# A change to a kernel

A Trainium2 kernel in Tile. Each change is traced through the code before it is run; then its result is given, and at the end why.

## The inputs

From the reference program:

~~~python
D_MODEL = 1024
BATCH = 1
SEQ = 1024
DEPTH = 1
GRID_W = 64
CTX_LEN = 256
LRU_WIDTH = 1024
LRU_HEADS = 8
LRU_HEAD_DIM = LRU_WIDTH // LRU_HEADS
LRU_C = 8.0
CONV_WIDTH = 4
CONV_PAD_LEFT = 2
CONV_PAD_RIGHT = CONV_WIDTH - 1 - CONV_PAD_LEFT
FOURIER_WIDTH = 512
FOURIER_GROUPS = 4
FOURIER_GROUP_DIM = FOURIER_WIDTH // FOURIER_GROUPS
N_BRANCHES = 2
IN_COLS = 2 * LRU_WIDTH + FOURIER_WIDTH + N_BRANCHES * D_MODEL
D_FF = 4 * D_MODEL
N_MOD = 6
EPS = 1e-6
POS_MAX_PERIOD = 10000.0
kernel_name = "hybrid_rglru_fnet_dit_block"
_drawn_inputs = setup_inputs
def setup_inputs(seed: int = 0) -> dict:
    key = jax.random.key(seed)
    ks = jax.random.split(key, 24)
    f32 = jnp.float32
    nrm = lambda k, shape, fan_in: jax.random.normal(k, shape, f32) * (fan_in ** -0.5)
    u = jax.random.uniform(ks[12], (DEPTH, 2, LRU_WIDTH), f32, minval=0.9, maxval=0.999)
    s = u ** (1.0 / LRU_C)
    lam = jnp.log(s) - jnp.log1p(-s)
    return {
        "x": jax.random.normal(ks[0], (BATCH, SEQ, D_MODEL), f32),
        "c": jax.random.normal(ks[1], (BATCH, D_MODEL), f32),
        "ctx": jax.random.normal(ks[2], (BATCH, CTX_LEN, D_MODEL), f32),
        "c_ctx": jax.random.normal(ks[3], (D_MODEL,), f32),
        "w_mod": nrm(ks[4], (DEPTH, D_MODEL, N_MOD * D_MODEL), D_MODEL),
        "b_mod": 0.01 * jax.random.normal(ks[5], (DEPTH, N_MOD * D_MODEL), f32),
        "g_mix": 1.0 + 0.05 * jax.random.normal(ks[6], (DEPTH, D_MODEL), f32),
        "w_in": nrm(ks[7], (DEPTH, D_MODEL, IN_COLS), D_MODEL),
        "conv_w": nrm(ks[8], (DEPTH, CONV_WIDTH, LRU_WIDTH), CONV_WIDTH),
        "conv_b": 0.01 * jax.random.normal(ks[9], (DEPTH, LRU_WIDTH), f32),
        "w_a": nrm(ks[10], (DEPTH, 2, LRU_HEADS, LRU_HEAD_DIM, LRU_HEAD_DIM), LRU_HEAD_DIM),
        "b_a": 0.01 * jax.random.normal(ks[11], (DEPTH, 2, LRU_WIDTH), f32),
        "w_x": nrm(ks[13], (DEPTH, 2, LRU_HEADS, LRU_HEAD_DIM, LRU_HEAD_DIM), LRU_HEAD_DIM),
        "b_x": 0.01 * jax.random.normal(ks[14], (DEPTH, 2, LRU_WIDTH), f32),
        "lam": lam,
        "w_lru_out": nrm(ks[15], (DEPTH, LRU_WIDTH, D_MODEL), LRU_WIDTH),
        "w_f_out": nrm(ks[16], (DEPTH, FOURIER_WIDTH, D_MODEL), FOURIER_WIDTH),
        "w_out": nrm(ks[17], (DEPTH, D_MODEL, D_MODEL), D_MODEL),
        "g_mlp": 1.0 + 0.05 * jax.random.normal(ks[18], (DEPTH, D_MODEL), f32),
        "w1": nrm(ks[19], (DEPTH, D_MODEL, D_FF), D_MODEL),
        "w2": nrm(ks[20], (DEPTH, D_FF, D_MODEL), D_FF),
        "g_final": 1.0 + 0.05 * jax.random.normal(ks[21], (D_MODEL,), f32),
    }
def setup_inputs(seed=0):
    import zlib
    import numpy as np
    out = dict(_drawn_inputs(seed))
    spreads = {}
    factors = {'conv_b': 4.135, 'b_a': 55.934, 'b_x': 22.208}
    for name, (base, spread) in spreads.items():
        noise = np.random.default_rng([zlib.crc32(name.encode()), seed]).standard_normal(out[name].shape)
        drawn = base * np.exp(spread * noise) if base else spread * noise
        out[name] = __import__('jax').numpy.asarray(drawn.astype(out[name].dtype))
    for name, factor in factors.items():
        out[name] = (out[name] * factor).astype(out[name].dtype)
    return out
~~~

## The kernel

This version passes the check below. Parts that the changes do not touch are left out, as marked.

~~~python
import math
from contextlib import ExitStack, contextmanager
import numpy as np
import concourse.bass as bass
import concourse.tile as tile
from concourse import mybir
from concourse._compat import with_exitstack
from concourse.masks import make_identity
F32 = mybir.dt.float32
F32R = mybir.dt.float32r
BF16 = mybir.dt.bfloat16
I32 = mybir.dt.int32
AF = mybir.ActivationFunctionType
ALU = mybir.AluOpType
P = 128
D = 1024
T = 1024
TC = 256
TL = T + TC
KT = 8
FF = 4096
HB = 512
NK = 258
PAGE = 1032
EPS = 1e-6
PRIO = 600
GC0 = math.sqrt(2.0 / math.pi)
GC1 = GC0 * 0.044715
V_C, V_CC, V_GMIX, V_GMLP, V_CW, V_CB, V_BA, V_BX, V_LAM = 0, 8, 16, 24, 32, 64, 72, 88, 104
V_SH1, V_SC1, V_SH2, V_SC2 = 120, 128, 136, 144
NV = 152
WIN_UY, WIN_UF, WIN_GA, WIN_GB = 8, 16, 20, 28
def f32(ap):
    return ap.bitcast(F32)
@with_exitstack
def block_kernel(es: ExitStack, tc: tile.TileContext, a, out):
    nc = tc.nc
    V, S, PE, G = nc.vector, nc.scalar, nc.tensor, nc.gpsimd
    dma = nc.sync.dma_start
    const = es.enter_context(tc.tile_pool(name="const", bufs=1))
    wp = es.enter_context(tc.tile_pool(name="wp", bufs=4))
    sm = es.enter_context(tc.tile_pool(name="sm", bufs=4))
    pg = es.enter_context(tc.tile_pool(name="pg", bufs=24))
    pools = {}
    def psum_pool(name, bufs):
        if "open" in pools:
            pools["open"].__exit__(None, None, None)
        pools["open"] = tc.tile_pool(name=name, bufs=bufs, space=bass.MemoryType.PSUM, reuse_waits="tile")
        pools["psum"] = pools["open"].__enter__()
    psum_pool("psum", 3)
    es.callback(lambda: pools["open"].__exit__(None, None, None))
    dram = es.enter_context(tc.tile_pool(name="dram", bufs=1, space=bass.MemoryType.DRAM))
    uid = [0]
    def nm(s):
        uid[0] += 1
        return f"{s}_{uid[0]}"
    def page(shape, dt=F32, pool=None, tag="s"):
        return (pool or pg).tile(shape, dt, tag=tag, name=nm("pg"))
    def mm_ps():
        return pools["psum"].tile([P, 1024], F32, tag="mm", name=nm("mm"))
    def sm_ps():
        return pools["psum"].tile([P, HB], F32, tag="sm", name=nm("smp"), bufs=2)
    def bank():
        return pools["psum"].tile([P, HB], F32, tag="bk", name=nm("bk"))
    def wr_tile():
        return wp.tile([P, 1024], F32, tag="wr", name=nm("wr"))
    def tiny(w, dt=F32):
        return sm.tile([P, 32], dt, tag="tiny", name=nm("tiny"), bufs=12)[:, 0:w]
    def split(src, hi, lo):
        return S.activation(hi, src, AF.Copy), V.tensor_tensor(lo, src, f32(hi), ALU.subtract)
    @contextmanager
    def after(*ops):
        with ExitStack() as st:
            for o in ops:
                st.enter_context(tc.issue_after(o.ins))
            yield
    class Stream:
        def __init__(self, items):
            self.items, self.raw, self.done, self.i = items, [], [], 0
        def take(self, prio=PRIO):
            if prio is not None:
                with tc.high_priority(offset=prio):
                    self.ahead()
            w = self.done[self.i]
            self.done[self.i] = None
            self.i += 1
            return w
        def ahead(self, split_to=None, load_to=None):
# ... lines 89 to 93 left out
            while len(self.done) < min(self.i + 3 if split_to is None else split_to, len(self.items)):
                j = len(self.done)
                r, shape = self.raw[j], self.items[j][1]
                h, l = (wp.tile([P, 1024], F32R, tag=t, name=nm(t), bufs=n)[:, 0:shape[1] * shape[2]]
# ... lines 98 to 114 left out
    def passes(w, x):
        return ((w[0], x[0]), (w[0], x[1]), (w[1], x[0]))
    ident = const.tile([P, P], F32, name="ident")
    make_identity(nc, ident)
    ones = const.tile([P, 1], F32, name="ones")
    V.memset(ones, 1.0)
    eps = const.tile([P, 1], F32, name="eps")
    V.memset(eps, EPS)
    pv = const.tile([P, NV], F32, name="pv")
    half = const.tile([P, 48], F32, name="half")
    def col(i, t=pv):
        return t[:, i:i + 1]
# ... lines 127 to 138 left out
        t2 = tiny(16)
# ... lines 140 to 143 left out
    silu = const.tile([P, 16], F32, name="silu")
    gb = const.tile([P, 16], F32, name="gb")
    lneg = const.tile([P, 16], F32, name="lneg")
    lhalf = const.tile([P, 16], F32, name="lhalf")
    def prep_lam():
        lam = pv[:, V_LAM:V_LAM + 16]
        ab, z, d, s2, acc = tiny(16), tiny(16), tiny(16), tiny(16), tiny(16)
        V.scalar_tensor_tensor(ab, lam, -1.0, lam, ALU.mult, ALU.max)
        S.activation(z, ab, AF.Exp, scale=-1.0)
# ... lines 153 to 164 left out
        V.tensor_scalar(lhalf, acc, -2.0, None, ALU.mult)
    def rstd(ss):
        r = tiny(ss.shape[1])
        S.activation(r, ss, AF.Sqrt, scale=1.0 / D, bias=eps)
        V.reciprocal(r, r)
        return r
    def square_sum(src, dst):
        j = sm.tile([P, 1024], BF16, tag="jk", name=nm("jk"), bufs=2)
        S.activation(j[:, 0:src.shape[1]], src, AF.Square, accum_out=dst)
    ga_d = dram.tile([KT, P, T], F32, name="ga_d")
    z_d = dram.tile([KT, P, T], F32, name="z_d")
    gt_d = dram.tile([2, D], F32, name="gt_d")
    gyb_d = dram.tile([KT, P, T], F32, name="gyb_d")
    x2_d = dram.tile([KT, P, D], F32, name="x2_d")
    act_d = dram.tile([FF // P, P, T], F32, name="act_d")
    mod = const.tile([P, 64], F32, name="mod")
    M_SH1, M_GS1, M_SHC, M_GSC, M_SH2, M_GS2 = 0, 8, 16, 24, 32, 40
    gacc, nacc = const.tile([P, D], F32, name="gacc"), [0]
    def gemv_load(kp, new):
        wm = [new([P, 2, 4 * P]) for _ in range(4)]
        for i in range(4):
            dma(wm[i], a["wm0"][kp, :, 2 * i:2 * i + 2, :])
        return wm
    def gemv_acc(wm, which, acc=None, ks=range(KT)):
        if acc is None:
            acc = gacc[:, 4 * P * (nacc[0] % 2):4 * P * (nacc[0] % 2 + 1)]
            nacc[0] += 1
        for k in ks:
            sc = col(8 * which + k, silu)
            w = wm[k // 2][:, k % 2, :]
            if k == 0:
                V.tensor_scalar(acc, w, sc, None, ALU.mult)
            else:
                V.scalar_tensor_tensor(acc, w, sc, acc, ALU.mult, ALU.add)
        return acc
    def gemv_cols(kp, which, acc, ps=None):
        ps = sm_ps() if ps is None else ps
        for j in range(4):
            PE.matmul(ps[:, j:j + 1], acc[:, P * j:P * (j + 1)], ones, start=True, stop=True)
        b, kt = (M_SH1, M_SHC)[which] + 2 * kp, 2 * kp
        d = mod[:, b + 8:b + 10]
        V.tensor_tensor(mod[:, b:b + 2], ps[:, 0:4:2], pv[:, V_SH1 + kt:V_SH1 + kt + 2], ALU.add)
        V.tensor_tensor(d, ps[:, 1:4:2], pv[:, V_GMIX + kt:V_GMIX + kt + 2], ALU.mult)
        V.tensor_tensor(d, d, gb[:, kt:kt + 2], ALU.add)
    class Gemvs:
        def __init__(self):
            self.order, self.k, self.acc = [1, 2, 0, 3], 0, gacc
        def steps(self, n, last=None):
            if self.k == KT:
                self.reduce()
            with after(*([last] if last else [])):
                for k in range(self.k, self.k + n):
                    w = wr_tile()
                    dma(w, a["wm1"][k, :, self.order[0] * D:(self.order[0] + 1) * D])
                    if k == 0:
                        V.tensor_scalar(self.acc, w, col(k, silu), None, ALU.mult)
                    else:
                        V.scalar_tensor_tensor(self.acc, w, col(k, silu), self.acc, ALU.mult, ALU.add)
                    self.k = k + 1
        def reduce(self):
            c0 = self.order.pop(0)
            self.k = 0
            if c0 in (0, 3):
                self.rows(c0 // 3)
            else:
                self.cols(c0)
        def rows(self, i):
            br = wr_tile()
            dma(br[0:1], a["brow"][i:i + 1])
            for h in range(2):
                s = slice(h * HB, (h + 1) * HB)
                ps = sm_ps()
                PE.matmul(ps[0:1], ones, self.acc[:, s], start=True, stop=True)
                V.tensor_tensor(br[0:1, s], br[0:1, s], ps[0:1], ALU.add)
            dma(gt_d[i:i + 1], br[0:1])
        def cols(self, c0):
            ps = sm_ps()
            for k in range(KT):
                PE.matmul(ps[:, k:k + 1], self.acc[:, k * P:(k + 1) * P], ones, start=True, stop=True)
            if c0 == 1:
                V.tensor_tensor(mod[:, M_SH2:M_SH2 + 8], ps[:, 0:8], pv[:, V_SH2:V_SH2 + 8], ALU.add)
            else:
                d = mod[:, M_GS2:M_GS2 + 8]
                V.tensor_tensor(d, ps[:, 0:8], pv[:, V_GMLP:V_GMLP + 8], ALU.mult)
                V.tensor_tensor(d, d, gb[:, 8:16], ALU.add)
# ... lines 250 to 252 left out
    a64 = const.tile([P, 2, 2, NK], F32R, tag="gt", name="a64")
    def lat_mm(ps, w, k):
        for i, (l, r) in enumerate(passes(w, hT[k])):
            for h in range(2):
                PE.matmul(ps[:, h * HB:(h + 1) * HB], l[:, k, :], r[:, h * HB:(h + 1) * HB],
                          start=k == 0 and i == 0, stop=k == KT - 1 and i == 2)
    def mm_lat(prio=PRIO):
        w = weights.take(prio)
        ps = mm_ps()
        for k in range(KT):
            lat_mm(ps, w, k)
        return ps
    with tc.tile_pool(name="xp", bufs=16, reuse_waits="tile") as xp:
        def xpage(shape, dt=F32):
            return page(shape, dt, xp, "x")
# ... lines 268 to 291 left out
        def add_pos(i):
            V.tensor_tensor(xs[i][:, 0:HB], xs[i][:, 0:HB], pos[i], ALU.add)
            V.tensor_tensor(xs[i][:, HB:D], xs[i][:, HB:D], ec2, ALU.add)
            square_sum(xs[i], ss[:, i:i + 1])
            rs.append(tiny(1))
            S.activation(rs[i], ss[:, i:i + 1], AF.Sqrt, scale=1.0 / D, bias=eps)
        def normalise(i):
            V.reciprocal(rs[i], rs[i])
            if i % 2 == 0 or i == KT - 1:
                S.activation(xs[i], xs[i], AF.Copy, scale=rs[i])
            else:
                V.tensor_scalar(xs[i], xs[i], rs[i], None, ALU.mult)
        def transposed(kt):
            pss = [sm_ps() for _ in range(2)]
            for h in range(2):
                for i in range(4):
                    PE.transpose(pss[h][:, i * P:(i + 1) * P], xs[4 * h + i][:, kt * P:(kt + 1) * P], ident)
            return pss
        def modulate(kt, pss, between=None):
            hf = xpage([P, T])
            for h in range(2):
                s = slice(h * HB, (h + 1) * HB)
                S.activation(hf[:, s], pss[h], AF.Identity, scale=col(M_GS1 + kt, mod), bias=col(M_SH1 + kt, mod))
                if between:
                    split(hf[:, s], *(t[:, s] for t in hT[kt]))
                    between(h)
            if not between:
                split(hf, *hT[kt])
# ... lines 320 to 343 left out
            def uf_mm(kt, gs=range(3)):
                for g in gs:
                    lat_mm(psf[g], wuf[g], kt)
# ... lines 347 to 366 left out
        def merge_gate(m, new=xpage):
            ps = mm_lat()
            g = new([P, T])
            S.activation(g, ps, AF.Tanh, scale=0.5)
            dma(ga_d[m], g)
        dcs = sm.tile([P, 130], F32, tag="dcs", name="dcs", bufs=1)
        dma(dcs, a["dcs"])
        dch = sm.tile([P, 130], F32R, tag="dch", name="dch", bufs=1)
        dcl = sm.tile([P, 130], F32R, tag="dcl", name="dcl", bufs=1)
        split(dcs, dch, dcl)
        tab = []
        def load_tab(i):
            r = page([P, 2, 2, NK], F32, xp, "x")
            dma(r, a["tab"][i])
            h, l = page([P, 2, 2, NK], F32R, xp, "x"), page([P, 2, 2, NK], F32R, xp, "x")
            split(r, h, l)
            tab.append((h, l, r))
        e256 = sm.tile([P, 2, 2], F32, tag="e256", name="e256", bufs=1)
        pq = [[page([P, 4, 256], F32R, xp, "x") for _ in range(2)] for _ in range(2)]
        p64 = sm.tile([P, 4, 4], F32, tag="p64", name="p64", bufs=1)
        def fourier_in(psu):
            u = xpage([P, T])
            S.activation(u, psu, AF.Copy)
            return u
# ... lines 391 to 421 left out
        def load_ctx():
            sc_ = tiny(2)
            for i in range(2):
                xt = xpage([P, D])
                dma(xt, a["ctx"][i * P:(i + 1) * P])
                square_sum(xt, sc_[:, i:i + 1])
                xcn.append(xt)
            r = rstd(sc_)
            for i in range(2):
                S.activation(xcn[i], xcn[i], AF.Copy, scale=r[:, i:i + 1])
        def ctx_in(kt):
            ps = sm_ps()
            for i in range(2):
                PE.transpose(ps[:, i * P:(i + 1) * P], xcn[i][:, kt * P:(kt + 1) * P], ident)
            hf = sm.tile([P, TC], F32, tag="jk", name=nm("hfc"), bufs=2)
            S.activation(hf, ps[:, 0:TC], AF.Identity, scale=col(M_GSC + kt, mod), bias=col(M_SHC + kt, mod))
            split(hf, hC[kt // 4][0][:, kt % 4, :], hC[kt // 4][1][:, kt % 4, :])
# ... lines 439 to 462 left out
        es256 = sm.tile([P, 3], F32, tag="es256", name="es256", bufs=1)
        V.tensor_copy(es256[:, 0:2], pse[:, 0:2])
        V.tensor_copy(es256[0:4, 2:3], pse[0:4, 2:3])
        ps = mm_ps()
# ... lines 467 to 495 left out
    with tc.tile_pool(name="lp", bufs=14, reuse_waits="tile") as lp:
        def lt(dt=F32, n=TL):
            return lp.tile([P, n], dt, tag="l" if n == TL else "t", name=nm("l"), bufs=12 if n == TL else 2)
        def conv(hd):
            w = weights.take()
            ps, pc = mm_ps(), sm_ps()
            for k in range(KT):
                lat_mm(ps, w, k)
                for i, (l, r) in enumerate(passes(w, hC[k // 4])):
                    PE.matmul(pc[:, 0:TC], l[:, k, :], r[:, k % 4, :],
                              start=k == 0 and i == 0, stop=k == KT - 1 and i == 2)
            with tc.high_priority(offset=150):
                return conv_out(hd, ps, pc)
        def conv_out(hd, ps, pc):
            xc = lt()
            for src, o0, n in ((ps, 0, T), (pc, T, TC)):
                dst = xc[:, o0:o0 + n]
                S.activation(dst, src[:, 0:n], AF.Identity, scale=col(V_CW + 16 + hd), bias=col(V_CB + hd))
                for k, d0, d1, s0 in ((0, 2, n, 0), (1, 1, n, 0), (3, 0, n - 1, 1)):
                    V.scalar_tensor_tensor(dst[:, d0:d1], src[:, s0:s0 + d1 - d0], col(V_CW + 8 * k + hd),
                                           dst[:, d0:d1], ALU.mult, ALU.add)
            xh, xl = lt(F32R), lt(F32R)
            split(xc, xh, xl)
            return xc, xh, xl
# ... lines 520 to 563 left out
        def gelu_out(hd, y):
            ps = mm_lat(PRIO if hd + 1 < KT else None)
            t = lt(n=T)
            S.activation(t, ps, AF.Square, scale=math.sqrt(GC1))
            V.scalar_tensor_tensor(t, t, GC0, ps, ALU.add, ALU.mult)
            S.activation(t, t, AF.Tanh)
            V.scalar_tensor_tensor(t, t, 1.0, ps, ALU.add, ALU.mult)
            V.scalar_tensor_tensor(t, t, 0.5, y, ALU.mult, ALU.mult)
            if hd + 1 < KT:
                dma(z_d[hd], t)
            return t
        def fourier_out(m):
# ... lines 576 to 597 left out
            U, W = uv
# ... lines 599 to 624 left out
        def load_z(k):
            hi, lo = page([P, T], F32R), page([P, T], F32R)
            r = wr_tile()
            dma(r, z_d[k])
            split(r, hi, lo)
            return hi, lo
# ... lines 631 to 644 left out
        hi, lo = page([P, T], F32R), page([P, T], F32R)
        split(t, hi, lo)
        zlast = (hi, lo)
    with tc.tile_pool(name="yp", bufs=17, reuse_waits="tile") as yp:
        def ypage(shape, dt=F32):
            return page(shape, dt, yp, "y")
        z += [load_z(k) for k in range(4, KT - 1)]
        z.append(zlast)
        gt = const.tile([P, D], F32, tag="gt", name="gt1")
        dma(gt, gt_d[0].partition_broadcast(P))
        def load_split(src, hi, lo, gate=None):
            r = wr_tile()[:, 0:src.shape[1]]
            dma(r, src)
            if gate is not None:
                V.tensor_tensor(r, r, gate, ALU.mult)
            split(r, hi, lo)
        def load_wo(dh, k):
            s = slice(dh * HB, (dh + 1) * HB)
            t = (page if dh else ypage)([P, 2, HB], F32R)
            load_split(a["w_out"][k * P:(k + 1) * P, s], t[:, 0], t[:, 1])
            return t
        merged, wo = [], [[], []]
        def merge_mm(ps, w, k0, k1):
            for k in range(k0, k1):
                for i, (l, r) in enumerate(passes(w, z[k])):
                    for h in range(2):
                        PE.matmul(ps[:, h * HB:(h + 1) * HB], l[:, k, :], r[:, h * HB:(h + 1) * HB],
                                  start=k == 0 and i == 0, stop=k == KT - 1 and i == 2)
        def merge_out(m, ps):
            gm, gy = (wr_tile() for _ in range(2))
            dma(gm, ga_d[m])
            dma(gy, gyb_d[m])
            V.scalar_tensor_tensor(gm, gm, 1.0, ps, ALU.add, ALU.mult)
            V.tensor_tensor(gy, gy, gm, ALU.add)
            pool = page if m < 4 else ypage
            merged.append([pool([P, 2, HB], F32R) for _ in range(2)])
            for h, t in enumerate(merged[m]):
                src = gy[:, h * HB:(h + 1) * HB]
                S.activation(t[:, 0], src, AF.Copy, scale=0.5)
                V.scalar_tensor_tensor(t[:, 1], src, 0.5, f32(t[:, 0]), ALU.mult, ALU.subtract)
        pss, ws = [mm_ps() for _ in range(2)], [weights.take() for _ in range(2)]
        for k0, k1 in ((0, 4), (4, 8)):
            for ps, w in zip(pss, ws):
                merge_mm(ps, w, k0, k1)
        for m in range(KT):
            if m >= 2:
                pss.append(mm_ps())
                merge_mm(pss[m], weights.take(), 0, KT)
            merge_out(m, pss[m])
            if m >= 4:
                wo[0] += [load_wo(0, 2 * (m - 4) + k) for k in range(2)]
        x2 = [page([P, D]) for _ in range(KT)]
        h2 = [[None] * KT for _ in range(2)]
        ss2 = tiny(8)
        xn = [None] * KT
        def norm_tile(i):
            square_sum(x2[i], ss2[:, i:i + 1])
            r = rstd(ss2[:, i:i + 1])
            xn[i] = ypage([P, D])
            V.tensor_scalar(xn[i], x2[i], r, None, ALU.mult)
            dma(x2_d[i], x2[i])
        def norm_block(kt, h, dst, on_vector, ps):
            for i in range(4):
                PE.transpose(ps[:, i * P:(i + 1) * P], xn[4 * h + i][:, kt * P:(kt + 1) * P], ident)
            if on_vector:
                V.tensor_scalar(dst, ps, col(M_GS2 + kt, mod), col(M_SH2 + kt, mod), ALU.mult, ALU.add)
            else:
                S.activation(dst, ps, AF.Identity, scale=col(M_GS2 + kt, mod), bias=col(M_SH2 + kt, mod))
        hf, tb = [], {n: [None] * 4 for n in ("b11", "b21", "b22", "t1", "t2", "t3", "t4")}
        def norm_half0():
            for k in range(4):
                hf.append(page([P, 2, HB]))
                for j in range(2):
                    norm_block(k + 4 * j, 0, hf[k][:, j], j == 1, sm_ps())
                    t = ypage([P, 2, HB], F32R)
                    split(hf[k][:, j], t[:, 0], t[:, 1])
                    tb[("b11", "b21")[j]][k] = (t[:, 0], t[:, 1])
        def half1_sums(k):
            g, t12, t34 = ypage([P, 2, HB]), *(wr_tile().rearrange("p (a b) -> p a b", b=HB) for _ in range(2))
            for j in range(2):
                norm_block(k + 4 * j, 1, g[:, j], False, bank())
            b11, b21, b12, b22 = hf[k][:, 0], hf[k][:, 1], g[:, 0], g[:, 1]
            G.tensor_tensor(t34[:, 0], b22, b12, ALU.subtract)
            V.tensor_tensor(t12[:, 0], b12, b11, ALU.subtract)
            V.tensor_tensor(t12[:, 1], b22, t12[:, 0], ALU.subtract)
            G.tensor_tensor(t34[:, 1], b21, t12[:, 1], ALU.subtract)
            return b22, t12, t34
        def half1_split(k, b22, t12, t34):
            t = page([P, 2, HB], F32R)
            split(b22, t[:, 0], t[:, 1])
            tb["b22"][k] = (t[:, 0], t[:, 1])
            for src, names in ((t12, ("t1", "t2")), (t34, ("t3", "t4"))):
                hi, lo = page([P, 2, HB], F32R), page([P, 2, HB], F32R)
                split(src, hi, lo)
                for j, n in enumerate(names):
                    tb[n][k] = (hi[:, j], lo[:, j])
        def out_mm(ps, dh, i, k0, k1):
            for k in range(k0, k1):
                m = [merged[k][i // 4][:, j, i % 4 * P:(i % 4 + 1) * P] for j in range(2)]
                for j, (l, r) in enumerate(passes(m, (wo[dh][k][:, 0], wo[dh][k][:, 1]))):
                    PE.matmul(ps, l, r, start=k == 0 and j == 0, stop=k == KT - 1 and j == 2)
        NE = 4
        class Pair:
            def __init__(self, n):
                self.n, self.w, self.f2 = n, {}, None
            def load(self):
                self.r = [wr_tile() for _ in range(2)]
                for j, r in enumerate(self.r):
                    dma(r, a["w1"][2 * self.n + j])
            def early_load(self):
                self.r0 = page([P, 2 * HB])
                dma(self.r0, a["w1"][2 * self.n])
            def early_top(self, new):
                self.put(self.r0, ("a11", "a12"), new([P, 2 * HB], F32R), new([P, 2 * HB], F32R))
            def put(self, src, names, hi, lo):
                split(src, hi, lo)
                for j, n in enumerate(names):
                    self.w[n] = tuple(t[:, j * HB:(j + 1) * HB] for t in (hi, lo))
            def hl(self):
                return tuple(wp.tile([P, 1024], F32R, tag=t, name=nm(t), bufs=3) for t in ("wh", "wl"))
            def top(self):
                self.put(self.r[0], ("a11", "a12"), *self.hl())
            def sums13(self):
                self.x = [(ypage if self.n else page)([P, 2 * HB]) for _ in range(2)]
                (a11, a12), (a21, a22) = ([r[:, j * HB:(j + 1) * HB] for j in range(2)] for r in self.r)
                self.q = a11, a12, a21, a22
                V.tensor_tensor(self.x[0][:, 0:HB], a21, a22, ALU.add)
                V.tensor_tensor(self.x[1][:, 0:HB], a11, a21, ALU.subtract)
            def sums24(self):
                a11, a12, a21, a22 = self.q
                V.tensor_tensor(self.x[0][:, HB:], self.x[0][:, 0:HB], a11, ALU.subtract)
                V.tensor_tensor(self.x[1][:, HB:], a12, self.x[0][:, HB:], ALU.subtract)
            def s12(self):
                self.put(self.x[0], ("s1", "s2"), *self.hl())
            def s34(self):
                self.put(self.x[1], ("s3", "s4"), *self.hl())
            def last(self):
                t = ypage([P, 2 * HB], F32R)
                self.put(self.q[3], ("a22",), t[:, 0:HB], t[:, HB:])
            def mm(self, ps, wn, tn, first):
                for k in range(4):
                    w = [t[:, k * P:(k + 1) * P] for t in self.w[wn]]
                    for i, (l, r) in enumerate(passes(w, tb[tn][k])):
                        PE.matmul(ps, l, r, start=first and k == 0 and i == 0, stop=k == 3 and i == 2,
                                  skip_group_check=not first)
            def p1(self, new=page):
                self.A = bank()
                self.mm(self.A, "a11", "b11", True)
                self.f1 = new([P, T])
                self.e = None if self.n < NE else ypage([P, 2 * HB])
                self.p = self.f1[:, HB:] if self.e is None else self.e[:, 0:HB]
                S.activation(self.p, self.A, AF.Copy)
            def p2(self):
                self.mm(self.A, "a12", "b21", False)
                S.activation(self.f1[:, 0:HB], self.A, AF.Relu)
            def p6(self):
                self.B = bank()
                self.e = ypage([P, 2 * HB]) if self.e is None else self.e
                self.mm(self.B, "s2", "t2", True)
                V.tensor_tensor(self.e[:, HB:], self.p, self.B, ALU.add)
            def p5(self):
                self.C = bank()
                self.mm(self.C, "s1", "t1", True)
            def p7(self):
                self.f2 = page([P, T]) if self.f2 is None else self.f2
                self.mm(self.B, "s3", "t3", False)
                V.tensor_tensor(self.f2[:, HB:], self.p, self.B, ALU.add)
                V.tensor_tensor(self.f2[:, HB:], self.f2[:, HB:], self.C, ALU.add)
            def p4(self):
                self.mm(self.B, "a22", "t4", False)
            def out4(self):
                V.tensor_tensor(self.f2[:, 0:HB], self.p, self.B, ALU.add)
                self.put_out(self.f2, 1)
            def p3(self):
                self.mm(self.C, "s4", "b22", False)
            def out3(self):
                V.tensor_tensor(self.f1[:, HB:], self.e[:, HB:], self.C, ALU.add)
                self.put_out(self.f1, 0)
            def put_out(self, t, j):
                V.scalar_tensor_tensor(t, t, 0.0, t, ALU.max, ALU.mult)
                dma(act_d[2 * self.n + j], t)
        NP = FF // P // 2
        pr = [Pair(n) for n in range(NP)]
        def first_pair():
            with tc.high_priority(offset=PRIO):
                pr[0].load()
                pr[0].top()
                pr[0].sums13()
                pr[0].sums24()
                pr[0].s12()
                pr[0].s34()
                pr[0].last()
        for i in range(KT):
            dma(x2[i], a["x"][i * P:(i + 1) * P])
        for dh in range(2):
            s = slice(dh * HB, (dh + 1) * HB)
            pss = []
            def out_ps():
                t = mm_ps()
                pss.extend([t[:, 0:HB], t[:, HB:2 * HB]])
# ... lines 845 to 849 left out
            for i in range(KT):
# ... lines 851 to 854 left out
                g = sm.tile([P, HB], F32, tag="jk", name=nm("g"), bufs=2)
                if dh == 0:
                    pos = page([P, D])
                    dma(pos, a["pos"][i * P:(i + 1) * P])
                    V.tensor_tensor(x2[i], x2[i], pos, ALU.add)
                    if i % 2 == 0:
                        gv.steps(1)
                    if i >= 2:
                        wo[1].append(load_wo(1, i - 2))
                    if i == KT - 1:
                        wo[1] += [load_wo(1, k) for k in (6, 7)]
                with tc.high_priority(offset=150 if dh else 0):
                    V.tensor_tensor(g, pss[i], gt[:, s], ALU.mult)
                    V.tensor_tensor(x2[i][:, s], x2[i][:, s], g, ALU.add)
                if dh == 1:
                    norm_tile(i)
# ... lines 871 to 873 left out
            if dh == 0:
                gv.reduce()
        gt2 = const.tile([P, D], F32, tag="gt", name="gt2")
        dma(gt2, gt_d[1].partition_broadcast(P))
        def halves(ps):
            return ps[:, 0:HB], ps[:, HB:2 * HB]
        def finish(i, r=None):
            if r is None:
                square_sum(x2[i], ssf[:, i:i + 1])
                r = rstd(ssf[:, i:i + 1])
            V.scalar_tensor_tensor(x2[i], x2[i], r, gfin, ALU.mult, ALU.mult)
            dma(out[i * P:(i + 1) * P], x2[i])
        def tail():
            i, psl = mlp2.last
            hs = (slice(0, HB), slice(HB, D))
            xg = ypage([P, D])
            st, rp = tiny(2), tiny(1)
            square_sum(x2[i - 1], ssf[:, i - 1:i])
            S.activation(rp, ssf[:, i - 1:i], AF.Sqrt, scale=1.0 / D, bias=eps)
            for h, s in enumerate(hs):
                V.tensor_tensor(xg[:, s], psl[h], gt2[:, s], ALU.mult)
                V.tensor_tensor(x2[i][:, s], x2[i][:, s], xg[:, s], ALU.add)
                square_sum(x2[i][:, s], st[:, h:h + 1])
                V.tensor_tensor(xg[:, s], x2[i][:, s], gfin[:, s], ALU.mult)
                if h == 0:
                    V.reciprocal(rp, rp)
                    finish(i - 1, rp)
            V.tensor_tensor(ssf[:, i:i + 1], st[:, 0:1], st[:, 1:2], ALU.add)
            r = tiny(1)
            S.activation(r, ssf[:, i:i + 1], AF.Sqrt, scale=1.0 / D, bias=eps)
            V.reciprocal(r, r)
            S.activation(xg[:, hs[1]], xg[:, hs[1]], AF.Copy, scale=r)
            V.tensor_scalar(xg[:, hs[0]], xg[:, hs[0]], r, None, ALU.mult)
            for s in hs[::-1]:
                dma(out[i * P:(i + 1) * P, s], xg[:, s])
        class Mlp2:
            CHUNKS, NPL = ((0, 5), (5, 5), (10, 4)), 2
            SRC = {"x": (0, 0, 1, 1), "y": (1, 0, 0, 1), "z": (1, 1, 0, 0), "w": (0, 1, 1, 0)}
            RING = ("wr",) * 4 + ("y",) * 6 + ("wh", "wl") * 3 + ("s",)
            PAGE = "_yyxzwy"
            ACC = ((0, 0), (1, 1), (0, 1), (0, 1), (1, 1), (0, 0), (1, 0))
            ON, SUB = (2, 3, 4, 6), (2, 4)
            def __init__(self):
                self.units = [(c, u) for c in range(len(self.CHUNKS)) for u in range(7)]
                self.src = [{n: [None] * g for n in "xyzw"} for _, g in self.CHUNKS]
                self.op, self.ps, self.acc, self.slot, self.pl, self.last = {}, {}, {}, 0, [], None
            def ring(self):
                tag = self.RING[self.slot % len(self.RING)]
                self.slot += 1
                if tag in ("y", "s"):
                    return (ypage if tag == "y" else page)([P, 2 * HB], F32R)
                return wp.tile([P, 2 * HB], F32R, tag=tag, name=nm(tag), bufs=4 if tag == "wr" else 3)
            def load(self, c, names, new=page, ks=None):
                n0, g = self.CHUNKS[c]
                for k in ks or range(g):
                    for n in names:
                        r, ca, cb, d = self.SRC[n]
                        t = self.src[c][n][k] = new([P, 2 * HB])
                        self.load_act(t, c, k, r, ca)
                        f = 2 * (n0 + k) + cb
                        dma(t[:, HB:], a["w2"][f * P:(f + 1) * P, d * HB:(d + 1) * HB])
            def load_act(self, t, c, k, r, ca):
                dma(t[:, 0:HB], act_d[2 * (self.CHUNKS[c][0] + k) + ca][:, r * HB:(r + 1) * HB])
            def split(self, i, ks=None):
                if i >= len(self.units):
                    return
                c, u = self.units[i]
                p, op = self.src[c], self.op.setdefault(i, [])
                for k in ks or range(self.CHUNKS[c][1]):
                    hi, lo = self.ring(), self.ring()
                    if u == 0:
                        split(p["x"][k][:, 0:HB], hi[:, 0:HB], lo[:, 0:HB])
                        split(p["z"][k][:, HB:], hi[:, HB:], lo[:, HB:])
                    else:
                        split(p[self.PAGE[u]][k], hi, lo)
                    op.append((hi, lo))
            def sums(self, i):
                if i >= len(self.units):
                    return
                c, u = self.units[i]
                for k in range(self.CHUNKS[c][1] if 1 <= u <= 5 else 0):
                    x, y, z, w = (self.src[c][n][k] for n in "xyzw")
                    (xl, _), (yl, yr), (zl, zr), (wl, wr) = map(halves, (x, y, z, w))
                    if u == 1:
                        V.tensor_tensor(y, y, z, ALU.add)
                    elif u == 2:
                        V.tensor_tensor(y, y, x, ALU.subtract)
                    elif u == 3:
                        V.tensor_tensor(xl, wl, yl, ALU.subtract)
                    elif u == 4:
                        V.tensor_tensor(zl, zl, yl, ALU.subtract)
                        V.tensor_tensor(zr, yr, zr, ALU.subtract)
                    elif u == 5:
                        V.tensor_tensor(yr, wr, yr, ALU.subtract)
                        self.load_act(y, c, k, 1, 1)
            def mm(self, i):
                c, u = self.units[i]
                self.ps[i] = self.ps[i - 2] if u in self.ON else [mm_ps() for _ in range(2)]
                op, t = self.op.pop(i), [h for ps in self.ps[i] for h in halves(ps)]
                for k, hl in enumerate(op):
                    for j in range(4):
                        m = [q[:, j * P:(j + 1) * P] for q in hl]
                        for n, (l, r) in enumerate(passes(m, [q[:, HB:] for q in hl])):
                            PE.matmul(t[j], l, r, start=u not in self.ON and k == 0 and n == 0,
                                      stop=k == len(op) - 1 and n == 2, skip_group_check=u in self.ON)
            def evac(self, i):
                if i < 0:
                    return
                c, u = self.units[i]
                d = self.ACC[u]
                for j, ps in enumerate(self.ps[i]):
                    if (d, j) not in self.acc:
                        t = self.acc[d, j] = ypage([P, 2 * HB])
                        S.activation(t, ps, AF.Copy, scale=-1.0 if u in self.SUB else 1.0)
                    else:
                        t = self.acc[d, j]
                        V.tensor_tensor(t, t, ps, ALU.subtract if u in self.SUB else ALU.add)
            def begin(self):
                with tc.high_priority(offset=PRIO):
                    self.load(0, "xz", ypage, range(3))
                    self.load(0, "xz", page, range(3, 5))
                    self.load(0, "y")
            def plain(self, f):
                ra, rw = page([P, T]), page([P, D])
                dma(ra, act_d[f])
                dma(rw, a["w2"][f * P:(f + 1) * P])
                t = [page([P, T], F32R) for _ in range(4)]
                split(ra, t[0], t[1])
                split(rw, t[2], t[3])
                self.pl.append((t[:2], t[2:]))
            def run(self):
                nu, last = len(self.units), len(self.CHUNKS) - 1
                f0 = 2 * sum(self.CHUNKS[-1])
                for i, (c, u) in enumerate(self.units):
                    self.evac(i - 1)
                    if u >= 3 and c < last:
                        self.load(c + 1, "xzyw"[u - 3])
                    self.split(i + 1)
                    self.sums(i + 2)
                    if u >= 3 and c == last:
                        self.plain(f0 + u - 3)
                    self.mm(i)
                for j in range(KT):
                    tag = ("wr",) * 4 + ("wh", "wl") * 2
                    x2[j] = wp.tile([P, D], F32, tag=tag[j], name=nm("x2"), bufs=4 if j < 4 else 3)
                    dma(x2[j], x2_d[j])
                dma(gfin, a["g_final"].partition_broadcast(P))
                self.evac(nu - 1)
                hs = (slice(0, HB), slice(HB, D))
                for i in (KT - 1, *range(KT)):
                    z = [self.acc[(i // 4, h), i % 4 // 2][:, i % 2 * HB:(i % 2 + 1) * HB] for h in range(2)]
                    if i == KT - 1 and not self.last:
                        self.last = i, None
                        for h, s in enumerate(hs):
                            V.tensor_tensor(z[h], z[h], gt2[:, s], ALU.mult)
                            V.tensor_tensor(x2[i][:, s], x2[i][:, s], z[h], ALU.add)
                        continue
                    if i < KT - 1:
                        ps, t = mm_ps(), ypage([P, D])
                        self.plain_mm(halves(ps), i, (0, 1))
                        for h, s in enumerate(hs):
                            V.tensor_tensor(t[:, s], z[h], ps[:, s], ALU.add)
                        V.tensor_tensor(t, t, gt2, ALU.mult)
                        V.tensor_tensor(x2[i], x2[i], t, ALU.add)
                    else:
                        self.last = i, [mm_ps()[:, 0:HB] for _ in range(2)]
                        for h in range(2):
                            self.plain_mm(self.last[1], i, (h,))
                    if 0 < i < KT - 1:
                        finish(i - 1)
                tail()
            def plain_mm(self, ps, i, hs):
                for f, (av, wv) in enumerate(self.pl):
                    for j, (l, r) in enumerate(passes([t[:, i * P:(i + 1) * P] for t in av], wv)):
                        for h in hs:
                            PE.matmul(ps[h], l, r[:, h * HB:(h + 1) * HB],
                                      start=f == 0 and j == 0, stop=f == 2 * self.NPL - 1 and j == 2)
        ssf, gfin, mlp2 = tiny(8), gacc, Mlp2()
        psum_pool("banks", 8)
        with tc.manual_schedule(engines={mybir.EngineType.PE, mybir.EngineType.DVE, mybir.EngineType.Activation}):
            pr[1].early_load()
            pr[1].early_top(page)
            pr[0].p1()
            h1 = [half1_sums(0)]
            pr[2].early_load()
            pr[0].p2()
            pr[1].p1()
            pr[2].early_top(page)
            h1.append(half1_sums(1))
            half1_split(0, *h1[0])
            pr[3].early_load()
            pr[1].p2()
            pr[2].p1()
            pr[3].early_top(ypage)
            h1.append(half1_sums(2))
            half1_split(1, *h1[1])
            pr[2].p2()
            pr[3].p1(ypage)
            h1.append(half1_sums(3))
            half1_split(2, *h1[2])
            pr[3].p2()
            pr[1].load()
            half1_split(3, *h1[3])
            pr[1].sums13()
            for n in range(NP):
                c, nx, early = pr[n], pr[n + 1] if n + 1 < NP else None, n < NE
                if n > NE:
                    c.p1()
                    pr[n - 1].out4()
                if n == 0 or not early:
                    c.p6()
                if n and early:
                    pr[n - 1].out3()
                if nx:
                    nx.sums24()
# ... lines 1089 to 1091 left out
                else:
                    c.f2 = page([P, T])
                    mlp2.begin()
                if n + 1 == NE:
                    nx.top()
                c.p7()
                if early:
                    if n + 1 < NE:
                        nx.p6()
                        nx.s34()
                        nx.last()
                    else:
                        nx.p1()
                    c.p4()
                    c.p3()
# ... lines 1107 to 1109 left out
                else:
# ... lines 1111 to 1114 left out
                    c.out3()
                if nx and n + 1 >= NE:
                    nx.s34()
                    nx.last()
                if n + 2 < NP:
                    pr[n + 2].load()
                    pr[n + 2].sums13()
                if not early:
                    c.p4()
            mlp2.load(0, "w")
            mlp2.split(0, range(2))
            pr[NP - 1].out4()
            mlp2.split(0, range(2, 5))
            mlp2.sums(1)
            psum_pool("psum2", 4)
            mlp2.run()
def _sincos(pos, dim):
    half = dim // 2
    freqs = np.exp(np.float32(-math.log(10000.0)) * np.arange(half, dtype=np.float32) / np.float32(half))
    ang = pos.astype(np.float32)[:, None] * freqs[None, :].astype(np.float32)
    return np.concatenate([np.sin(ang), np.cos(ang)], axis=-1).astype(np.float32)
def _tables():
    c = {}
    c["er"] = _sincos(np.arange(16), 512)
    ec = _sincos(np.arange(64), 512)
    c["pos"] = np.concatenate([np.repeat(c["er"], 64, 0), np.tile(ec, (16, 1))], 1)
# ... lines 1141 to 1163 left out
def _pages(w):
    k, n = w.shape
    return w.reshape(k // P, P, n // P, P).transpose(2, 1, 0, 3)
# ... lines 1167 to 1186 left out
    wr = np.concatenate([np.zeros_like(wf[:, 0:1]), wf[:, :64:-1]], 1)
# ... lines 1188 to 1195 left out
def kernel(**inputs):
# ... lines 1197 to 1201 left out
    for n, v in arrays.items():
        feed[f"in_{n}"] = v
        aps[n] = nc.dram_tensor(f"in_{n}", v.shape, mybir.dt.from_np(v.dtype), kind="ExternalInput").ap()
    out = nc.dram_tensor("out", (T, D), F32, kind="ExternalOutput").ap()
# ... lines 1206 to 1210 left out
~~~

## The check

Each version is built for the chip and then run in the instruction-level simulator with its race detector on. The run must end, and the outputs must be finite and agree with the reference within bounds. A version can fail by a data race, a semaphore race, a deadlock, NaN or inf, wrong values, a read of memory that it has not written, or a refusal by the build. The simulator fills memory that was never written with NaN and refuses most reads of bytes that still belong to an earlier tile. Tile gives a tile its slot at its first write; tiles of one tag take their slots in the order in which the code first writes them, while other ready work may be reordered; a deadlock over slots is found when the kernel is built.

## Change 1, to the kernel above

~~~diff
--- before.py
+++ after.py
@@ -729,15 +729,16 @@
             V.tensor_tensor(t12[:, 1], b22, t12[:, 0], ALU.subtract)
             G.tensor_tensor(t34[:, 1], b21, t12[:, 1], ALU.subtract)
             return b22, t12, t34
-        def half1_split(k, b22, t12, t34):
-            t = page([P, 2, HB], F32R)
-            split(b22, t[:, 0], t[:, 1])
-            tb["b22"][k] = (t[:, 0], t[:, 1])
-            for src, names in ((t12, ("t1", "t2")), (t34, ("t3", "t4"))):
-                hi, lo = page([P, 2, HB], F32R), page([P, 2, HB], F32R)
-                split(src, hi, lo)
-                for j, n in enumerate(names):
-                    tb[n][k] = (hi[:, j], lo[:, j])
+        def half1_split(k, b22, t12, t34, part):
+            if part == 1:
+                t = page([P, 2, HB], F32R)
+                split(b22, t[:, 0], t[:, 1])
+                tb["b22"][k] = (t[:, 0], t[:, 1])
+            src, names = ((t12, ("t1", "t2")), (t34, ("t3", "t4")))[part]
+            hi, lo = page([P, 2, HB], F32R), page([P, 2, HB], F32R)
+            split(src, hi, lo)
+            for j, n in enumerate(names):
+                tb[n][k] = (hi[:, j], lo[:, j])
         def out_mm(ps, dh, i, k0, k1):
             for k in range(k0, k1):
                 m = [merged[k][i // 4][:, j, i % 4 * P:(i % 4 + 1) * P] for j in range(2)]
@@ -877,35 +878,11 @@
         dma(gt2, gt_d[1].partition_broadcast(P))
         def halves(ps):
             return ps[:, 0:HB], ps[:, HB:2 * HB]
-        def finish(i, r=None):
-            if r is None:
-                square_sum(x2[i], ssf[:, i:i + 1])
-                r = rstd(ssf[:, i:i + 1])
+        def finish(i):
+            square_sum(x2[i], ssf[:, i:i + 1])
+            r = rstd(ssf[:, i:i + 1])
             V.scalar_tensor_tensor(x2[i], x2[i], r, gfin, ALU.mult, ALU.mult)
             dma(out[i * P:(i + 1) * P], x2[i])
-        def tail():
-            i, psl = mlp2.last
-            hs = (slice(0, HB), slice(HB, D))
-            xg = ypage([P, D])
-            st, rp = tiny(2), tiny(1)
-            square_sum(x2[i - 1], ssf[:, i - 1:i])
-            S.activation(rp, ssf[:, i - 1:i], AF.Sqrt, scale=1.0 / D, bias=eps)
-            for h, s in enumerate(hs):
-                V.tensor_tensor(xg[:, s], psl[h], gt2[:, s], ALU.mult)
-                V.tensor_tensor(x2[i][:, s], x2[i][:, s], xg[:, s], ALU.add)
-                square_sum(x2[i][:, s], st[:, h:h + 1])
-                V.tensor_tensor(xg[:, s], x2[i][:, s], gfin[:, s], ALU.mult)
-                if h == 0:
-                    V.reciprocal(rp, rp)
-                    finish(i - 1, rp)
-            V.tensor_tensor(ssf[:, i:i + 1], st[:, 0:1], st[:, 1:2], ALU.add)
-            r = tiny(1)
-            S.activation(r, ssf[:, i:i + 1], AF.Sqrt, scale=1.0 / D, bias=eps)
-            V.reciprocal(r, r)
-            S.activation(xg[:, hs[1]], xg[:, hs[1]], AF.Copy, scale=r)
-            V.tensor_scalar(xg[:, hs[0]], xg[:, hs[0]], r, None, ALU.mult)
-            for s in hs[::-1]:
-                dma(out[i * P:(i + 1) * P, s], xg[:, s])
         class Mlp2:
             CHUNKS, NPL = ((0, 5), (5, 5), (10, 4)), 2
             SRC = {"x": (0, 0, 1, 1), "y": (1, 0, 0, 1), "z": (1, 1, 0, 0), "w": (0, 1, 1, 0)}
@@ -916,7 +893,7 @@
             def __init__(self):
                 self.units = [(c, u) for c in range(len(self.CHUNKS)) for u in range(7)]
                 self.src = [{n: [None] * g for n in "xyzw"} for _, g in self.CHUNKS]
-                self.op, self.ps, self.acc, self.slot, self.pl, self.last = {}, {}, {}, 0, [], None
+                self.op, self.ps, self.acc, self.slot, self.pl = {}, {}, {}, 0, []
             def ring(self):
                 tag = self.RING[self.slot % len(self.RING)]
                 self.slot += 1
@@ -1020,14 +997,8 @@
                 dma(gfin, a["g_final"].partition_broadcast(P))
                 self.evac(nu - 1)
                 hs = (slice(0, HB), slice(HB, D))
-                for i in (KT - 1, *range(KT)):
+                for i in range(KT):
                     z = [self.acc[(i // 4, h), i % 4 // 2][:, i % 2 * HB:(i % 2 + 1) * HB] for h in range(2)]
-                    if i == KT - 1 and not self.last:
-                        self.last = i, None
-                        for h, s in enumerate(hs):
-                            V.tensor_tensor(z[h], z[h], gt2[:, s], ALU.mult)
-                            V.tensor_tensor(x2[i][:, s], x2[i][:, s], z[h], ALU.add)
-                        continue
                     if i < KT - 1:
                         ps, t = mm_ps(), ypage([P, D])
                         self.plain_mm(halves(ps), i, (0, 1))
@@ -1037,11 +1008,12 @@
                         V.tensor_tensor(x2[i], x2[i], t, ALU.add)
                     else:
                         self.last = i, [mm_ps()[:, 0:HB] for _ in range(2)]
-                        for h in range(2):
+                        for h, s in enumerate(hs):
+                            V.tensor_tensor(z[h], z[h], gt2[:, s], ALU.mult)
+                            V.tensor_tensor(x2[i][:, s], x2[i][:, s], z[h], ALU.add)
                             self.plain_mm(self.last[1], i, (h,))
-                    if 0 < i < KT - 1:
+                    if i:
                         finish(i - 1)
-                tail()
             def plain_mm(self, ps, i, hs):
                 for f, (av, wv) in enumerate(self.pl):
                     for j, (l, r) in enumerate(passes([t[:, i * P:(i + 1) * P] for t in av], wv)):
@@ -1054,26 +1026,30 @@
             pr[1].early_load()
             pr[1].early_top(page)
             pr[0].p1()
+            pr[2].early_load()
+            pr[1].p1()
             h1 = [half1_sums(0)]
-            pr[2].early_load()
+            pr[2].early_top(page)
+            half1_split(0, *h1[0], 0)
             pr[0].p2()
-            pr[1].p1()
-            pr[2].early_top(page)
+            pr[2].p1()
+            pr[3].early_load()
             h1.append(half1_sums(1))
-            half1_split(0, *h1[0])
-            pr[3].early_load()
+            pr[3].early_top(page)
+            half1_split(1, *h1[1], 0)
             pr[1].p2()
-            pr[2].p1()
-            pr[3].early_top(ypage)
+            pr[3].p1(ypage)
+            half1_split(0, *h1[0], 1)
             h1.append(half1_sums(2))
-            half1_split(1, *h1[1])
+            half1_split(2, *h1[2], 0)
+            half1_split(1, *h1[1], 1)
+            h1.append(half1_sums(3))
             pr[2].p2()
-            pr[3].p1(ypage)
-            h1.append(half1_sums(3))
-            half1_split(2, *h1[2])
+            half1_split(3, *h1[3], 0)
             pr[3].p2()
             pr[1].load()
-            half1_split(3, *h1[3])
+            for k in (2, 3):
+                half1_split(k, *h1[k], 1)
             pr[1].sums13()
             for n in range(NP):
                 c, nx, early = pr[n], pr[n + 1] if n + 1 < NP else None, n < NE
@@ -1128,6 +1104,21 @@
             mlp2.sums(1)
             psum_pool("psum2", 4)
             mlp2.run()
+        i, psl = mlp2.last
+        hs = (slice(0, HB), slice(HB, D))
+        xg = ypage([P, D])
+        st = tiny(2)
+        for h, s in enumerate(hs):
+            V.tensor_tensor(xg[:, s], psl[h], gt2[:, s], ALU.mult)
+            V.tensor_tensor(x2[i][:, s], x2[i][:, s], xg[:, s], ALU.add)
+            square_sum(x2[i][:, s], st[:, h:h + 1])
+            V.tensor_tensor(xg[:, s], x2[i][:, s], gfin[:, s], ALU.mult)
+        V.tensor_tensor(ssf[:, i:i + 1], st[:, 0:1], st[:, 1:2], ALU.add)
+        r = rstd(ssf[:, i:i + 1])
+        V.tensor_scalar(xg[:, hs[0]], xg[:, hs[0]], r, None, ALU.mult)
+        S.activation(xg[:, hs[1]], xg[:, hs[1]], AF.Copy, scale=r)
+        for s in hs:
+            dma(out[i * P:(i + 1) * P, s], xg[:, s])
 def _sincos(pos, dim):
     half = dim // 2
     freqs = np.exp(np.float32(-math.log(10000.0)) * np.arange(half, dtype=np.float32) / np.float32(half))
~~~

### Trace

1. The diff, hunk by hunk.
   - `half1_split` gains `part`: part 0 splits `t12`, part 1 splits `b22` and `t34`. Touches tags "s", "wr", "y".
   - `finish` loses its argument `r`; `tail` goes.
   - `Mlp2.__init__` no longer sets `self.last`.
   - `run` loops over `range(KT)`; the `z` terms of row block 7 move to the end; `finish(i - 1)` runs for every `i > 0`.
   - The opening of the manual schedule is reordered; `pr[3].early_top` now takes `page` instead of `ypage`.
   - The tail code moves after `mlp2.run()`, outside the manual schedule.

2. Does every operand exist under each part? `((t12, ("t1", "t2")), (t34, ("t3", "t4")))[part]` picks one source and its names. All of k = 0..3 receive part 0 and part 1: (0,0), (1,0), (0,1), (2,0), (1,1), (3,0), then (2,1) and (3,1) in the loop. The first reader of these names is `c.p6()` with `t2`, after all eight calls. `tb` is complete.

3. Can the "wr" ring (4 slots) lock the in-order engines? `pr[0].load()` took two, whose last reader is in `first_pair`, earlier. `half1_sums(0)` and `half1_sums(1)` take two each, making four live. `half1_split(0,…,0)`, `(1,…,0)` and `(0,…,1)` precede `half1_sums(2)`; live there is only `t34` of k=1, so two slots are free. After the sums and split (2,0), `t34` of 1 and 2 are live. Split (1,1) leaves one, and `half1_sums(3)` makes three. Split (3,0) leaves `t34` of 2 and 3. `pr[1].load()` comes before the part 1 splits of 2 and 3, which is suspicious, yet two slots are already free by code-earlier reads. No forward wait.

4. Does tag "s" (24 slots) overflow now that `pr[3].early_top(page)` adds two? Start with `hf`: 4.
   - `pr[1]` r0 and its hi/lo: peak 7, then 6 once r0 is read; `f1` of 0 gives 7.
   - `pr[2]` r0 8, `f1` of 1 9; sums(0) frees `hf[0]`, 8; `early_top` peaks at 10, leaves 9; split (0,0) 11; `f1` of 2 12.
   - `pr[3]` r0 13; sums(1) 12; `early_top` 14, then 13; split (1,0) 15; `pr[1].p2()` frees its pair, 13.
   - Split (0,1) adds three, 16; sums(2) 15; split (2,0) 17; split (1,1) 20; sums(3) 19; `pr[2].p2()` 17; split (3,0) 19; `pr[3].p2()` 17; splits (2,1) and (3,1) 20 and 23.
   
   The final 23 is 20 operand pages plus three `f1`. `c.p7()` of pair 0 takes the 24th as `f2`. It fits without waiting on a later instruction.

5. Tag "y" (17 slots). At the start: eight `b11`/`b21` tiles, `xn[4..7]`, and one from `last`, 13 in all. `g` of 0 and 1 give 15, both kept longer since `b22` is split in part 1. `pr[3].p1(ypage)` makes 16. Its matmuls are the last readers of the four `b11` tiles, leaving 12. Split (0,1) frees `g` of 0, 11; later values stay at or below 12. The ring is less loaded than 17 throughout.

6. PSUM: `bank()` has 8 slots of one bank. With A0 and A1 open, the two banks of sums(0) give 4. `pr[0].p2()` closes A0, A2 opens; sums(1) again gives 4; after `pr[1].p2()` A3 opens, and sums(2) and sums(3) find two open groups each. Does any `start=True` clear an open group's bits? The Trainium skill's PSUM page says such a matmul clears the whole 2 KiB bank over its quadrants. Each accumulator owns a full bank and `p2` resumes with `first=False` in its own, so interleaving pairs is harmless.

7. Operand readiness in the manual order. `pr[1].p1()` needs `early_top` of 1, written two calls earlier. `pr[2].p1()` follows `pr[2].early_top(page)`; `pr[3].p1(ypage)` follows its own. `p2` of each pair needs `b21` from `norm_half0` and `a12` from `early_top`. All dependencies point backwards in code order, and with steps 3 to 6 no slot wait points forwards. No cycle between PE, DVE and ACT appears.

8. Legality: `G.tensor_tensor` still touches only SBUF tiles (`g`, `hf`, `t12`, `t34`). The moved DVE operation `psl[h], gt2[:, s]` has one PSUM input. No new dtype is introduced.

9. `run` at i=0: `z` from `acc[(0, h), 0]`, plain product added, scaled by `gt2`, added to `x2[0]`; no finish. At i=4: `acc[(1, h), 0][:, 0:HB]`, then `finish(3)`. At i=7: `self.last` is assigned before any read. `z[h]` is scaled in place and added to `x2[7]`, and `plain_mm` fills `psl[h]`; then `finish(6)`. Rows 0..6 are finished exactly once. Removing the early pass removes the reader of `self.last` that came before its assignment, so the missing initial value is not met.

10. `mm_ps()` at i=7 takes two of four 2-bank slots. Those of earlier rows are read by the DVE additions that precede. Each half gets its own slot and its own `start=f == 0 and j == 0`. No bank is shared.

11. The tail sits at eight spaces: outside `manual_schedule`, inside the `yp` pool; `psum2` closes only through `es.callback`. So `ypage`, `psl`, `x2[7]`, `gt2` and `gfin` are alive. Reassigning `i`, `hs`, `r`, `st` at function level affects no printed closure, since those bind their own.

12. Tail values: `x2[7] += psl*gt2` by halves, sums into `st[:, 0]` and `st[:, 1]`, both written before the addition. `rstd` gives the reciprocal root. `xg` is `x2*gfin`, then each half is scaled once, on DVE or ACT, before its DMA. Both halves of `out` rows 896 to 1023 are written. Is any read unordered now that the order is not manual? Tile tracks RAW, WAR and WAW between these tiles and orders them by semaphores. "tiny" has 12 slots: `ssf`, `st` and short-lived roots fit.

13. Left-out lines 1089 to 1091 and 1107 to 1114 are untouched and follow the opening, whose end state matches step 4's count. The riskiest new access is the DMA of `pr[1].load()` ahead of the last `t34` splits. It is closed by `half1_split(3, *h1[3], 0)`, which releases the second slot it needs. No fault stands; the forecast is a pass.

Verdict before the run: it passes the check (chance of passing: 92 in 100).

### Result

The version passed the check. It also gave the right result on a Trainium2 chip.

## Why change 1 passed

A near version deadlocked:

~~~text
DeadlockException: Deadlock detected!
Tile wr_889_6100 (needed by I-6115, InstTensorTensor from kernel.py::728) is waiting for a slot of tag 'wr' of pool 'wp' (bufs=4); all of that tag's slots are held by wr_871_6020, wr_884_6081, wr_885_6082, wr_890_6101.
If the tiles on a line above must be live at the same time, raise bufs= for their tag or give some of them another tag.
  line 1197, in kernel: with tile.TileContext(nc) as tc:
~~~

From that version to this one:

~~~diff
--- before.py
+++ after.py
@@ -1042,9 +1042,9 @@
             half1_split(0, *h1[0], 1)
             h1.append(half1_sums(2))
+            half1_split(2, *h1[2], 0)
+            half1_split(1, *h1[1], 1)
             h1.append(half1_sums(3))
-            half1_split(2, *h1[2], 0)
             pr[2].p2()
             half1_split(3, *h1[3], 0)
-            half1_split(1, *h1[1], 1)
             pr[3].p2()
             pr[1].load()
~~~

The tightest place is the opening's use of tag `wr`, four slots. Each `half1_sums(k)` takes `t12` and `t34`; part 0 of `half1_split` frees `t12`, part 1 frees `t34`. After `half1_split(0, *h1[0], 1)` only `t34` of 1 is live. `half1_sums(2)` makes three. `half1_split(2, *h1[2], 0)` then leaves two and `half1_split(1, *h1[1], 1)` leaves one, so `half1_sums(3)` has room and ends at three.

The near version called `half1_sums(3)` at three live, with both splits after it. Its message has wr_889_6100 waiting at an `InstTensorTensor`, and the holders wr_871_6020, wr_884_6081, wr_885_6082 and wr_890_6101. These are likely `t34` of 1, `t12` and `t34` of 2, and `t34` of 3, which Pool writes first with `G.tensor_tensor(t34[:, 0], ...)`; the waiting tile is likely `t12` of 3. The splits that would free a slot need Vector instructions, which `manual_schedule` keeps behind the waiting one. The rule, from the code and the message: under a fixed engine order, the releases a first write needs must not depend on instructions that this order keeps behind it. The build found that cycle, so no near program existed to run.

The trace in hindsight. Step 3 decided it: it walked splits (2,0) and (1,1) before `half1_sums(3)`. False words:
- Step 3, "making four live": split (0,0) comes between, so three.
- Step 3, "two slots are free": one is live of four, so three.
- Step 5, "the last readers of the four `b11` tiles": every later pair's `p1` reads them. Hence "leaving 12", "11" and "at or below 12" are wrong: 16, then 15, and 16 again at sums 2 and 3. Its limit of 17 still holds.
- Step 7, "two calls earlier": three. Also "`a12` from `early_top`" for each pair: pair 0 gets its `a12` from `pr[0].top()` in `first_pair`, which is earlier still.

Steps 4 and 5 take their starting counts past left-out lines, and step 13 trusts the left-out middle. The pass settles the slot-cycle doubts there for the build.

To carry over. When calls are reordered inside a manual schedule, count the live tiles of each tag before every call that first writes new ones, and check that enough last reads stand earlier in the same engine order.
